# A change to a kernel

A Trainium2 kernel in raw Bass. Each change is traced through the code before it is run; then its result is given, and at the end why.

## The inputs

From the reference program:

~~~python
D_MODEL = 1024
BATCH = 1
SEQ = 512
DEPTH = 2
N_MIXERS = 2
N_LRU_LAYERS = (DEPTH + 1) // 2
N_FOX_LAYERS = DEPTH // 2
EPS = 1e-6
LRU_WIDTH = 1536
LRU_BLOCKS = 12
LRU_BLOCK_W = LRU_WIDTH // LRU_BLOCKS
CONV_WIDTH = 4
LRU_C = 8.0
FOX_HEADS = 16
FOX_HEAD_DIM = 64
FOX_WIDTH = FOX_HEADS * FOX_HEAD_DIM
Q_BLOCK = 128
NEG_INF = -1e30
D_CONV = D_MODEL
CONV_WIDTH_2 = 3
RET_HEADS = 4
RET_QK_DIM = 128
RET_V_DIM = 256
RET_QK = RET_HEADS * RET_QK_DIM
RET_V = RET_HEADS * RET_V_DIM
CHUNK = 128
ROPE_BASE = 10000.0
D_FF = 4 * D_MODEL
MAX_START = 1024
IN_SIZES = (D_CONV, D_CONV, D_CONV, RET_QK, RET_QK, RET_V, RET_V, D_MODEL, D_MODEL)
D_IN = 3 * D_CONV + 2 * RET_QK + 2 * RET_V + 2 * D_MODEL
_drawn_inputs = setup_inputs
def setup_inputs(seed=0):
    out = dict(first_inputs(seed))
    for name, value in second_inputs(seed + 1).items():
        if name != "x":
            out[name + "_2"] = value
    return out
def setup_inputs(seed=0):
    import zlib
    import numpy as np
    out = dict(_drawn_inputs(seed))
    spreads = {}
    factors = {'lru_ba': 8.0,
     'lru_bx': 8.0,
     'ret_norm_2': 7.135,
     'norm_final_2': 8.05,
     'norm_mlp_2': 3.457}
    for name, (base, spread) in spreads.items():
        noise = np.random.default_rng([zlib.crc32(name.encode()), seed]).standard_normal(out[name].shape)
        drawn = base * np.exp(spread * noise) if base else spread * noise
        out[name] = __import__('jax').numpy.asarray(drawn.astype(out[name].dtype))
    for name, factor in factors.items():
        out[name] = (out[name] * factor).astype(out[name].dtype)
    return out
~~~

## The kernel

This version passes the check below. Parts that the changes do not touch are left out, as marked.

~~~python
import math
from contextlib import ExitStack
import numpy as np
import concourse.bass as bass
from concourse import mybir
from concourse.alu_op_type import AluOpType as ALU
F32 = mybir.dt.float32
F32R = mybir.dt.float32r
BF16 = mybir.dt.bfloat16
I32 = mybir.dt.int32
ACT = mybir.ActivationFunctionType
AX_X = mybir.AxisListType.X
P = 128
SEQ = 512
# ... lines 15 to 22 left out
HEADS = 16
HD = 64
CONV2 = 3
RH = 4
# ... lines 27 to 32 left out
CB, CC, CU, CQ, CK, CV, CG, CGA, CGB = (int(v) for v in np.cumsum(
    [0, D, D, D, RH * RQK, RH * RQK, RH * RV, RH * RV, D]))
KT = 2
CW = KT * 512
RING = 4
AHEAD = 3
# ... lines 39 to 54 left out
K_IDENT = K_PICK + HEADS
K_MASK = K_IDENT + P
K_DECAY = K_MASK + P
K_COLS = K_DECAY + RH * SEQ
PARTS = 3
# ... lines 60 to 65 stand in the diff
ATANH = [1 / 13, 1 / 11, 1 / 9, 1 / 7, 1 / 5, 1 / 3]
def two_pi_parts():
    parts, rest = [], 2 * math.pi
    for _ in range(3):
        unit = 2.0 ** (math.floor(math.log2(rest)) - 7)
# ... lines 71 to 73 left out
class Step:
    def __init__(self, kind, chunks=0, turns=0, incs=None, **args):
        self.kind, self.chunks, self.turns, self.args = kind, chunks, turns, args
# ... lines 77 to 82 left out
        self.name, self.value, self.body = name, value, body
        self.count = 1
SPLIT = {"a_hi": 4, "a_lo": 4}
INCS = {
# ... lines 87 to 94 left out
    "lru_gate": {"act_out": 4},
    "gate_mul": {"vec": 4, **SPLIT},
    "residual": {},
# ... lines 98 to 124 left out
    def s(kind, chunks=0, turns=0, stats=False, **args):
# ... lines 126 to 139 left out
        return Step(kind, chunks, turns, incs, stats=stats, **args)
# ... lines 141 to 152 left out
        at = {"b": n // 2, "half": n % 2}
# ... lines 154 to 205 left out
def delta(item):
    if isinstance(item, Step):
        return step_delta(item)
    total = {k: 0 for k in COUNTED}
    for x in item.body:
        for k, v in delta(x).items():
            total[k] += v
    return {k: v * item.count for k, v in total.items()}
class Tally:
    def __init__(self):
        self.fixed = {k: 0 for k in COUNTED}
        self.loops = []
        self.mark = {}
        self.fresh_stats = False
        self.fresh_raw_sum = False
    def value(self, name, plus=0, times=1):
        out = times * self.fixed[name] + plus
        for _, var, per in self.loops:
            if per[name]:
                out = var * (times * per[name]) + out
        return out
    def var(self, name):
        return next(v for n, v, _ in reversed(self.loops) if n == name)
    def walk(self, eng, items, emit):
        for item in items:
            if isinstance(item, Step):
                before = dict(self.fixed)
                emit(item)
                assert self.fixed == before
                for k, v in step_delta(item).items():
                    self.fixed[k] += v
                continue
            if isinstance(item, Bind):
                self.loops.append((item.name, item.value, {k: 0 for k in COUNTED}))
                self.walk(eng, item.body, emit)
                self.loops.pop()
                continue
            per = delta(Loop("", 1, item.body))
            assert per["chunk"] % RING == 0 and per["turn"] % 2 == 0
            before = dict(self.fixed)
            with eng.Fori(0, item.count) as i:
                self.loops.append((item.name, i, per))
                self.walk(eng, item.body, emit)
                self.loops.pop()
            self.fixed = {k: before[k] + item.count * per[k] for k in COUNTED}
def build(nc, stream, xT, vecs, consts, positions, outT):
    steps = schedule()
    n_chunks = sum(delta(x)["chunk"] for x in steps)
    assert stream.shape[0] == n_chunks + AHEAD
    ctx = ExitStack()
    with ctx:
        def sb(name, shape, dt):
            return ctx.enter_context(nc.sbuf_tensor(name, shape, dt))
        def sem(name):
            return ctx.enter_context(nc.semaphore(name))
# ... lines 261 to 265 left out
        w_raw = sb("w_raw", [P, RING, CW], F32)
        w_hi = sb("w_hi", [P, RING, CW], F32R)
        w_lo = sb("w_lo", [P, RING, CW], F32R)
# ... lines 269 to 295 left out
        at = LT * SEQ + 4 * (SEQ + CONV1 - 1)
# ... lines 297 to 320 left out
        decay = area(A_TAIL, RH, SEQ)
        cos_t, sin_t = area(A_TAIL + RH * SEQ, SEQ), area(A_TAIL + RH * SEQ + SEQ, SEQ)
# ... lines 323 to 355 left out
        inputs_in = sem("inputs_in")
        vecs_in = sem("vecs_in")
        raw_half = sem("raw_half")
        hi_half = sem("hi_half")
        lo_half = sem("lo_half")
# ... lines 361 to 366 stand in the diff
        bank_ready = sem("bank_ready")
        evacuated = sem("evacuated")
        a_hi = sem("a_hi")
        a_lo = sem("a_lo")
        act_out = sem("act_out")
        vec = sem("vec")
        stats_ready = sem("stats_ready")
        sumsq_read = sem("sumsq_read")
        consts_ready = sem("consts_ready")
        rates_v = sem("rates_v")
        rates_a = sem("rates_a")
        norm_ready = sem("norm_ready")
        raw_sum_ready = sem("raw_sum_ready")
        raw_sum_read = sem("raw_sum_read")
        scores_ready = sem("scores_ready")
        max_ready = sem("max_ready")
        exp_ready = sem("exp_ready")
        probs_ready = sem("probs_ready")
        turned = sem("turned")
        turned_act = sem("turned_act")
        turned_vec = sem("turned_vec")
        o_ready = sem("o_ready")
        o_begun = sem("o_begun")
        o_copied = sem("o_copied")
        out_ready = sem("out_ready")
        stored = sem("stored")
        block = ctx.enter_context(nc.Block())
# ... lines 394 to 399 stand in the diff
        @block.sync
        def _(sp):
            def load_x(k):
                sp.dma_start(x[:, k, :], xT[k * P:(k + 1) * P, :]).then_inc(x_in[k], 16)
            load_x(0)
            sp.dma_start(w_raw[:, 0, 0:CW // 2], stream[0, :, 0:CW // 2]).then_inc(raw_half, 16)
            load_x(1)
            sp.dma_start(w_raw[:, 0, CW // 2:CW], stream[0, :, CW // 2:CW]).then_inc(raw_loaded[0], 16)
            for c in range(1, RING):
                sp.dma_start(w_raw[:, c, :], stream[c, :, :]).then_inc(raw_loaded[c], 16)
                load_x(2 * c)
                load_x(2 * c + 1)
# ... lines 412 to 425 stand in the diff
                sp.dma_start(outT[k * P:(k + 1) * P, :], x[:, k, :]).then_inc(stored, 16)
# ... lines 427 to 441 stand in the diff
            def begin_turn(plus=0):
                wait(pe, evacuated, T.value("turn", 4 * (plus - 1), 4))
                stats_bank_free()
                return 4 * ((T.fixed["turn"] + plus) % 2)
            def stats_bank_free():
                if T.fresh_stats:
                    pe.wait_ge(sumsq_read, T.value("stats"))
                    T.fresh_stats = False
            def raw_sum_bank_free():
# ... lines 451 to 456 stand in the diff
                in_one_bank = step.kind == "fk" and T.fixed["turn"] == T.mark["forget"] + 2
                wait(pe, evacuated, T.value("turn", -4 if in_one_bank else n + 1 - 8, 4))
            def product(step, tile, ready=None, tokens_out=False):
                part = step.args.get("part")
                set_ = 4 * (T.fixed["turn"] % 2)
                k_at = KT * step.args.get("done", step.chunks if part == "close" else 0)
                for c in range(step.chunks):
                    slot = (T.fixed["chunk"] + c) % RING
                    if step.args["stats"] and c == step.chunks - 1:
                        statistics(4 - set_)
                        T.fresh_stats = True
                    if step.args.get("rescale") and c == step.chunks - 1:
                        wait(pe, evacuated, T.value("turn", 0, 4))
                        pe.matmul(bank[4 - set_ + 2][:, :], ones[:, :], raw_sum, start=True, stop=True)\
                            .then_inc(raw_sum_ready, 1)
                        T.fresh_raw_sum = True
                    leading = T.fixed["chunk"] == 0 and c == 0
# ... lines 474 to 480 stand in the diff
                    for kt in range(KT):
                        k = k_at + KT * c + kt
                        if leading and kt == 0:
                            continue
                        if leading and kt == 1:
                            pe.wait_ge(lo_ready, 1)
# ... lines 487 to 490 left out
                        last = part != "open" and c == step.chunks - 1 and kt == KT - 1
                        for n in range(4):
# ... lines 493 to 499 left out
                            if tokens_out:
                                w = slice(kt * 512, kt * 512 + 512)
                                t = slice(n * P, n * P + P)
                                pe.matmul(out, a_h[:, t], w_hi[:, slot, w], start=first, stop=False)
                                pe.matmul(out, a_h[:, t], w_lo[:, slot, w], start=False, stop=False)
                                mm = pe.matmul(out, a_l[:, t], w_hi[:, slot, w], start=False, stop=last)
                            else:
                                w = slice(kt * 512 + n * P, kt * 512 + n * P + P)
                                pe.matmul(out, w_hi[:, slot, w], a_h, start=first, stop=False)
                                pe.matmul(out, w_hi[:, slot, w], a_l, start=False, stop=False)
                                mm = pe.matmul(out, w_lo[:, slot, w], a_h, start=False, stop=last)
                            if last:
                                mm.then_inc(bank_ready, 1)
                    if c < step.chunks - 1 or part == "open":
# ... lines 514 to 523 left out
            def first_tile():
# ... lines 525 to 532 left out
                for n in range(4):
                    pe.matmul(bank[n][:, :], w_lo[:, 0, n * P:n * P + P], h_hi[:, 0, :], start=False, stop=False)
# ... lines 535 to 543 left out
            def norm(step):
                if step.args["part"] == 0:
# ... lines 546 to 555 left out
            def fox_gate(step):
                of_h(step)
                if step.args["part"] == "close":
                    pe.wait_ge(o_copied, T.value("halves", 0, HEADS // 4))
            def conv(step):
                T.mark["xc", step.args["b"]] = T.value("a_lo", 4)
            def gate_mul(step):
                T.mark["y", step.args["b"], step.args.get("at", 0)] = T.value("a_lo")
            def gates(step):
                b, half = step.args["b"], step.args["half"]
# ... lines 566 to 572 stand in the diff
                    y = xc_slot(b, 2 * half + blk)
                    pe.matmul(bank[set_ + n][:, :], w_hi[:, slot, w], y_hi[:, y, :], start=True, stop=False)
                    pe.matmul(bank[set_ + n][:, :], w_hi[:, slot, w], y_lo[:, y, :], start=False, stop=False)
                    pe.matmul(bank[set_ + n][:, :], w_lo[:, slot, w], y_hi[:, y, :], start=False, stop=True)\
                        .then_inc(bank_ready, 1)
            def of_y(step):
                first = step.args.get("j", 0) == 0
                n_k = KT * step.chunks * (2 if "part" in step.args else 1)
                lru = step.args.get("k") == "lru"
                def slot(k):
                    if lru:
                        return 4 * step.args["b"] + k
                    return (8 + k if k < 4 else k - 4) if step.args.get("k") == "m" else k
# ... lines 586 to 594 left out
                        pe.wait_ge(a_lo, T.value("a_lo"))
                product(step, lambda k: (y_hi[:, slot(k), :], y_lo[:, slot(k), :]),
                        ready if step.kind == "residual" else all_ready)
            def forget(step):
                pe.wait_ge(consts_ready, CONSTS)
# ... lines 600 to 606 stand in the diff
                    out = bank[set_][:, :]
                    pe.matmul(out, w_hi[:, slot, w], h_hi[:, k, :], start=k == 0, stop=False)
                    pe.matmul(out, w_hi[:, slot, w], h_lo[:, k, :], start=False, stop=False)
                    mm = pe.matmul(out, w_lo[:, slot, w], h_hi[:, k, :], start=False, stop=k == DT - 1)
                mm.then_inc(bank_ready, 4)
                statistics(set_)
            def attention(step):
                half = T.var("half")
                def heads(count, plus=0):
                    return T.value("halves", plus, count * HEADS // 2)
                def scores(hh):
                    pe.wait_ge(vec, T.value("vec", 2 * (hh + 1) - HEADS))
                    for t in range(TT):
# ... lines 620 to 622 left out
                        q_cols = slice(t * P, n)
# ... lines 624 to 644 left out
                def value(pair, j):
                    for hh in (2 * pair, 2 * pair + 1):
                        rows = slice(HD * (hh % 2), HD * (hh % 2) + HD)
                        mm = pe.matmul(bank[7][rows, P * j:SEQ], v_tok[:, j, hh * HD:hh * HD + HD],
                                       probs_t(hh, j), start=j == 0, stop=j == TT - 1)
                    return mm
                def first_values(pair):
                    if pair:
                        pe.wait_ge(o_copied, T.value("halves", pair, HEADS // 4))
# ... lines 654 to 726 left out
            def prep(step):
                pe.wait_ge(consts_ready, MEMSETS)
                for _ in range(WARM):
                    pe.matmul(bank[7][:, 0:P], ones[:, :], ones[:, :], start=True, stop=True)
            kinds = {"prep": prep, "norm": norm, "x": of_h, "gates": gates, "lru_gate": of_h,
                     "residual": of_y, "forget": forget, "fq": of_h, "fk": of_h, "v": of_h,
                     "first_head": attention, "attention": attention, "last_turn": attention,
                     "last_head": attention, "fox_gate": fox_gate, "fold": nothing, "trig": nothing,
# ... lines 735 to 739 left out
            T.walk(pe, steps, lambda step: kinds[step.kind](step))
        def split_slots(T, step):
            for n in range(AHEAD, AHEAD + step.chunks):
                yield n, (T.fixed["chunk"] + n) % RING
        @block.scalar
        def _(act):
            T = Tally()
            A = nc.scalar
            part_before = [None]
            def split_ahead(step):
                opened = part_before[0] == "open"
# ... lines 751 to 756 stand in the diff
                        act.wait_ge(chunk_used, T.value("used", n - RING + 1))
                    loaded = 16 * ((T.fixed["chunk"] + n) // RING + 1)
# ... lines 759 to 765 stand in the diff
                    return
                if T.fixed["turn"] > 0:
                    wait(act, evacuated, T.value("turn", -4 if late else 0, 4))
                for s, name in ((vec, "vec"), (a_lo, "a_lo"), (act_out, "act_out"), (a_hi, "a_hi")):
                    wait(act, s, T.value(name, -4 if step.kind == "conv" and name == "act_out" else 0))
            def banks(n, plus=0):
                act.wait_ge(bank_ready, T.value("turn", 4 * plus + n + 1, 4))
            def statistics(step):
                act.wait_ge(stats_ready, T.value("stats", 1))
                set_ = 4 * (T.fixed["turn"] % 2)
                if step.kind != "forget":
                    set_ = 4 - set_
                folded = step.kind == "qk" and T.var("layer") == 0
                A.activation(rms[:, :], bank[set_ + 3][:, :], ACT.Sqrt, scale=1.0 / D,
                             bias=fold_eps if folded else eps_t[:, 0:1]).then_inc(sumsq_read, 1)
            def hi(n, src, slot):
                A.activation(y_hi[:, slot, :], src, ACT.Copy).then_inc(a_hi, 1)
            def prep(step):
                act.dma_start(vec_t[:, :], vecs).then_inc(vecs_in, 16)
                act.wait_ge(consts_ready, MEMSETS)
                A.activation(small[:, 79:80], eps_t[:, :], ACT.Copy)
                act.wait_ge(vecs_in, 16)
            def rates(step):
                act.wait_ge(consts_ready, CONSTS)
                act.wait_ge(rates_v, 1)
                A.activation(small[:, 0:LT], small[:, 0:LT], ACT.Exp, scale=-1.0).then_inc(rates_a, 1)
            def gain_column(step, k):
                g = step.args["gain"]
                if isinstance(g, int):
                    return vec_t[:, g + k:g + k + 1]
                base = V_LAYER + {"next": L_COLS + L_MIX, "mlp": L_MLP}[g] + k
                return vec_t[:, bass.ds(T.var("layer") * L_COLS + base, 1)]
            def norm(step):
                if T.fixed["turn"] == 0:
# ... lines 800 to 816 left out
            def first_norm(step):
# ... lines 818 to 821 left out
                def chunk(c):
                    cols = slice(CW // 2 if c == 0 else 0, CW)
                    act.wait_ge(raw_loaded[c], 16)
                    A.activation(w_hi[:, c, cols], w_raw[:, c, cols], ACT.Copy).then_inc(hi_ready, 1)
                if step.args["part"] == 0:
                    h(0)
                    act.wait_ge(raw_half, 16)
                    A.activation(w_hi[:, 0, 0:CW // 2], w_raw[:, 0, 0:CW // 2], ACT.Copy).then_inc(hi_half, 1)
# ... lines 830 to 847 left out
            def square(k, i, before=0):
                if i >= 2:
                    act.wait_ge(vec, T.value("vec", before + i - 1))
                A.activation(xsq[:, i % 2, :], x[:, k, :], ACT.Square).then_inc(act_out, 1)
            def taps(step):
                b = step.args["b"]
                for n in range(4):
# ... lines 855 to 857 left out
                    A.activation(xc[:, 4 * b + n, :], u_pad[:, n, CONV1 - 1:], ACT.Identity,
                                 scale=vec_t[:, col:col + 1], bias=vec_t[:, bias:bias + 1]).then_inc(act_out, 1)
# ... lines 860 to 872 left out
            def input_gate(step):
# ... lines 874 to 881 left out
                A.activation(g_t, g_t, ACT.Sqrt, scale=-1.0).then_inc(act_out, 1)
            def in_place(tile, func):
                for n in range(4):
                    act.wait_ge(evacuated, T.value("turn", n + 1, 4))
                    A.activation(tile(n), tile(n), func).then_inc(act_out, 1)
# ... lines 887 to 890 left out
            def lru_gate(step):
# ... lines 892 to 897 left out
            def q_hi_parts(step):
                for n in range(4):
                    act.wait_ge(evacuated, T.value("turn", n + 1, 4))
                    for s, rows in enumerate((slice(0, HD), slice(HD, P))):
                        A.activation(q_parts[rows, 2 * n + s, :], fq[rows, n, :], ACT.Copy).then_inc(act_out, 1)
            def k_hi_parts(step):
                for n in range(4):
                    act.wait_ge(evacuated, T.value("turn", n + 1, 4))
                    for s, rows in enumerate((slice(0, HD), slice(HD, P))):
                        for to in (slice(0, HD), slice(HD, P)):
                            A.activation(k_hi[to, 2 * n + s, :], fk[rows, n, :], ACT.Copy).then_inc(act_out, 1)
# ... lines 909 to 914 left out
            def log_sig(step):
                act.wait_ge(vec, T.value("vec", 2))
                A.activation(quarter(1), quarter(1), ACT.Exp, scale=-1.0).then_inc(act_out, 1)
# ... lines 918 to 921 left out
            def attention(step):
                def heads(count, plus=0):
                    return T.value("halves", plus, count * HEADS // 2)
                def exps(hh):
# ... lines 926 to 928 left out
                    for t in range(TT):
                        act.wait_ge(max_ready, heads(4, 4 * hh + t + 1))
                        at = P * t * (t + 1) // 2
                        A.activation(probs[:, hh % 2, at:at + P * (t + 1)], bank[t][:, 0:P * (t + 1)], ACT.Exp,
                                     scale=-1.0, bias=small[:, sm + 4 + t:sm + 5 + t],
                                     accum_out=small[:, sm + 8 + t:sm + 9 + t]).then_inc(exp_ready, 1)
                def copies(hh):
                    if hh >= 2:
                        act.wait_ge(o_begun, T.value("halves", hh // 2, HEADS // 4))
                    for j in range(2):
                        act.wait_ge(turned, heads(3, 3 * hh + j + 1))
                        A.activation(probs_t(hh, j), turned_bank(j)[:, 0:SEQ - P * j], ACT.Copy)\
# ... lines 941 to 950 left out
            def take_root():
                A.activation(rms_col[:, :], norm_banks(T)[0][:, 0:TT], ACT.Sqrt, scale=1.0 / D,
# ... lines 953 to 957 left out
            def fold(step):
                for i in range(DT // 2):
                    k = step.args["part"] * DT // 2 + i
                    added(i)
                    A.activation(h_hi[:, k, :], x[:, k, :], ACT.Copy, scale=fold_h[:, k:k + 1]).then_inc(a_hi, 1)
                    if i >= 2:
                        act.wait_ge(vec, T.value("vec", 2 * i - 2))
                    A.activation(xsq[:, i % 2, :], x[:, k, :], ACT.Square, scale=fold_sq[:, k:k + 1])\
                        .then_inc(act_out, 1)
                    A.activation(raw_sq[:, i % 2, :], x[:, k, :], ACT.Square).then_inc(act_out, 1)
            def residual(step):
                for i in range(DT // 2):
                    act.wait_ge(evacuated, T.value("turn", i + 1, 4))
                    A.activation(last_sq[:, i, :], x[:, DT // 2 + i, :], ACT.Square).then_inc(act_out, 1)
            def final(step):
# ... lines 973 to 978 stand in the diff
                A.activation(cos_t, area(1536, SEQ), ACT.Sin).then_inc(act_out, 1)
                act.wait_ge(vec, T.value("vec", 23))
                A.activation(fold_sq, fold_sq, ACT.Sqrt).then_inc(act_out, 1)
            def qk_step(step):
                vb = 1 + TT if step.args["stats"] else 0
                set_ = 4 * (T.fixed["turn"] % 2)
                for n in range(4):
# ... lines 986 to 988 left out
                    for a, b in ((0, RQK // 2), (RQK // 2, 0)):
                        A.activation(swap[a:a + RQK // 2, n % 2, :], bank[set_ + n][b:b + RQK // 2, :],
                                     ACT.Copy).then_inc(act_out, 1)
            def ret_out(step):
                act.wait_ge(vec, T.value("vec", TT + 6))
                A.activation(small[:, 72:76], small[:, 64:68], ACT.Sqrt, scale=1.0 / RV, bias=eps_t[:, 0:1])\
                    .then_inc(act_out, 1)
            def ret_turn(step):
                half = T.var("half")
# ... lines 998 to 1002 left out
            def gb_step(step):
                half = T.var("half")
                if step.args.get("rescale"):
                    act.wait_ge(raw_sum_ready, 1)
                    A.activation(raw_sum, bank[4 - 4 * (T.fixed["turn"] % 2) + 2][:, :], ACT.Sqrt, scale=1.0 / D,
                                 bias=eps_t[:, 0:1]).then_inc(raw_sum_read, 1)
                in_place(lambda n: m_t[:, half * 4 + n, :], ACT.Sigmoid)
            def ga_step(step):
                half = T.var("half")
# ... lines 1012 to 1022 left out
            def v_step(step):
                set_ = 4 * (T.fixed["turn"] % 2)
                to = v_tok if step.args["to"] == "fox" else rv
                for t in range(TT):
                    banks(t)
                    A.activation(to[:, t, :], bank[set_ + t][:, :], ACT.Copy, scale=rms_col[:, t:t + 1])\
# ... lines 1029 to 1031 left out
            kinds = {"prep": prep, "norm": norm, "x": x_step, "gates": gates, "lru_gate": lru_gate,
                     "taps": taps, "conv": conv, "input_gate": input_gate, "squares": squares,
                     "forget": forget, "log_sig": log_sig, "cumulate": cumulate, "residual": residual,
                     "first_head": attention, "attention": attention, "last_turn": attention,
                     "fox_gate": fox_gate, "fq": q_hi_parts, "fk": k_hi_parts,
                     "fold": fold, "trig": trig, "qk": qk_step, "ret_out": ret_out,
# ... lines 1038 to 1040 left out
            def emit(step):
                split_ahead(step)
                if step.kind == "residual" and not step.args.get("apart"):
                    return
                if step.kind in kinds and step.args.get("part") != "open":
                    join(step)
                    if step.args["stats"]:
                        statistics(step)
                    kinds[step.kind](step)
            T.walk(act, steps, emit)
        @block.vector
# ... lines 1052 to 1062 stand in the diff
                    wait(dve, evacuated, T.value("turn", -4 if late else 0, 4))
                for s, name in ((vec, "vec"), (a_lo, "a_lo"), (act_out, "act_out"), (a_hi, "a_hi")):
                    wait(dve, s, T.value(name, -4 if step.kind == "conv" and name == "act_out" else 0))
            def banks(n, plus=0):
                dve.wait_ge(bank_ready, T.value("turn", 4 * plus + n + 1, 4))
# ... lines 1068 to 1073 left out
            def the_bank(n):
                return bank[4 * (T.fixed["turn"] % 2) + n]
# ... lines 1076 to 1079 left out
            def split_lo(tile, slot, count=4):
                for n in range(count):
                    dve.wait_ge(a_hi, T.value("a_hi", n + 1))
                    V.tensor_tensor(y_lo[:, slot(n), :], tile(n), y_hi[:, slot(n), :].bitcast(F32),
                                    ALU.subtract).then_inc(a_lo, 1)
            def statistics(step):
# ... lines 1086 to 1090 left out
                for t in range(TT):
                    got(1 + t)
                    V.tensor_tensor_reduce(junk[:, :], rms[:, t * P:t * P + P], ident[:, :], 1.0, 0.0,
                                           ALU.mult, ALU.add, rms_col[:, t:t + 1]).then_inc(vec, 1)
# ... lines 1095 to 1101 left out
            def first_norm(step):
                def h(k):
                    lo_of_h(k, k % (DT // 2), gain_column(step, k))
                def add(k):
                    add_square(k, k % (DT // 2) + 1, k % (DT // 2))
                def chunk(c):
                    cols = slice(CW // 2 if c == 0 else 0, CW)
                    dve.wait_ge(hi_ready, c + 1)
                    V.tensor_tensor(w_lo[:, c, cols], w_raw[:, c, cols], w_hi[:, c, cols].bitcast(F32),
                                    ALU.subtract).then_inc(lo_ready, 1)
                if step.args["part"] == 0:
                    h(0)
                    dve.wait_ge(hi_half, 1)
                    V.tensor_tensor(w_lo[:, 0, 0:CW // 2], w_raw[:, 0, 0:CW // 2], w_hi[:, 0, 0:CW // 2].bitcast(F32),
                                    ALU.subtract).then_inc(lo_half, 1)
# ... lines 1117 to 1163 left out
            def lo_of_h(k, i, gain):
                dve.wait_ge(a_hi, T.value("a_hi", i + 1))
                V.scalar_tensor_tensor(out=h_lo[:, k, :], in0=x[:, k, :], scalar=gain,
                                       in1=h_hi[:, k, :].bitcast(F32), op0=ALU.mult,
                                       op1=ALU.subtract).then_inc(a_lo, 1)
# ... lines 1169 to 1192 left out
            def conv(step):
                b = step.args["b"]
                for tap in range(1, CONV1):
                    for n in range(4):
# ... lines 1197 to 1202 left out
                        V.scalar_tensor_tensor(out=xc[:, 4 * b + n, :], in0=u_pad[:, n, at:at + SEQ],
                                               scalar=vec_t[:, col:col + 1], in1=xc[:, 4 * b + n, :],
                                               op0=ALU.mult, op1=ALU.add).then_inc(vec, 1)
                split_lo(lambda n: xc[:, 4 * b + n, :], lambda n: xc_slot(b, n))
            def input_gate(step):
# ... lines 1208 to 1216 left out
                V.tensor_scalar(g_d, g_d, -1.0, 1.0, ALU.mult, ALU.add).then_inc(vec, 1)
            def scan(step):
# ... lines 1219 to 1221 left out
                for q in range(2):
                    V.tensor_tensor_scan(xc[:, blk + q, :], g_d[:, q, :], g_i[:, q, :], 0.0,
                                         ALU.mult, ALU.add).then_inc(vec, 1)
# ... lines 1225 to 1228 left out
            def lru_gate(step):
# ... lines 1230 to 1234 left out
            def residual(step):
                j = step.args["j"]
                for n in range(4):
# ... lines 1238 to 1240 left out
                    if step.args.get("apart") and n in (1, 2):
                        acted(n)
                        got(n - 1)
                        V.tensor_tensor(sumsq[:, :], sumsq[:, :], last_sq[:, n - 1, :], ALU.add).then_inc(vec, 1)
# ... lines 1245 to 1293 left out
            def fq_step(step):
# ... lines 1295 to 1298 left out
                for hh in range(HEADS // 2):
                    rows, other = own_rows(hh)
                    acted(hh + 1)
                    V.tensor_tensor(q_parts[other, hh, :], fq[rows, hh // 2, :], q_parts[rows, hh, :].bitcast(F32),
                                    ALU.subtract).then_inc(vec, 1)
            def fk_step(step):
                evacuate(lambda n: fk[:, n, :])
                for hh in range(HEADS // 2):
                    rows, other = own_rows(hh)
                    acted(2 * hh + 2)
                    for to in (rows, other):
                        V.tensor_tensor(k_lo[to, hh, :], fk[rows, hh // 2, :], k_hi[rows, hh, :].bitcast(F32),
                                        ALU.subtract).then_inc(vec, 1)
# ... lines 1312 to 1314 left out
            def attention(step):
# ... lines 1316 to 1340 left out
                def output(pair):
                    dve.wait_ge(o_ready, T.value("halves", pair + 1, HEADS // 4))
                    V.tensor_copy(fq[:, pair, :], bank[7][:, :]).then_inc(o_copied, 1)
# ... lines 1344 to 1347 left out
                if step.kind == "last_head":
                    output(HEADS // 4 - 1)
                    dve.wait_ge(o_copied, T.value("halves", HEADS // 4, HEADS // 4))
# ... lines 1351 to 1366 left out
            def fold(step):
                for i in range(DT // 2):
                    k = step.args["part"] * DT // 2 + i
                    lo_of_h(k, i, fold_h[:, k:k + 1])
                    for n, (to, square) in enumerate(((sumsq[:, :], xsq), (raw_sum, raw_sq))):
# ... lines 1372 to 1374 left out
                        else:
                            got(2 * i + n - 1)
                            V.tensor_tensor(to, to, square[:, k % 2, :], ALU.add).then_inc(vec, 1)
# ... lines 1378 to 1388 left out
            def trig(step):
# ... lines 1390 to 1395 left out
                dve.wait_ge(decay_in, 32)
# ... lines 1397 to 1417 left out
            def qk_step(step):
                vb = 1 + TT if step.args["stats"] else 0
                V.tensor_tensor(cos_r, cos_t, rms[:, :], ALU.mult).then_inc(vec, 1)
                V.tensor_tensor(sin_r, sin_t, rms[:, :], ALU.mult).then_inc(vec, 1)
                got(vb + 2)
                for n in range(4):
# ... lines 1424 to 1428 left out
                    V.tensor_tensor(qk[:, n, :], qk[:, n, :], swap[:, n % 2, :], ALU.add).then_inc(vec, 1)
# ... lines 1430 to 1438 left out
            def ret_out(step):
# ... lines 1440 to 1444 left out
                diff, mean, var = small[:, 56:60], small[:, 60:64], small[:, 64:68]
                got(TT)
                V.tensor_tensor(diff, parts[:, :, 1], parts[:, :, 4], ALU.subtract).then_inc(vec, 1)
                V.tensor_tensor(mean, parts[:, :, 1], parts[:, :, 4], ALU.add).then_inc(vec, 1)
                V.tensor_tensor(var, parts[:, :, 2], parts[:, :, 5], ALU.add).then_inc(vec, 1)
# ... lines 1450 to 1455 left out
                V.tensor_tensor(var, var, diff, ALU.add).then_inc(vec, 1)
# ... lines 1457 to 1459 left out
                for t in range(TT):
                    V.tensor_scalar(st[:, hh, t * RV:t * RV + RV], the_bank(t)[:, 0:RV],
                                    small[:, 60 + t:61 + t], small[:, 76 + t:77 + t],
                                    ALU.subtract, ALU.mult).then_inc(evacuated, 1)
# ... lines 1464 to 1506 left out
            def cb_step(step):
                half = T.var("half")
                for pair in range(2):
# ... lines 1510 to 1512 left out
                    for tap in range(CONV2):
                        for q in range(2):
# ... lines 1515 to 1520 left out
                            else:
                                got(vb + 2 * tap - 2 + q + 1)
                                V.scalar_tensor_tensor(out=tmp2[:, q, :], in0=z, scalar=col, in1=tmp2[:, q, :],
                                                       op0=ALU.mult, op1=ALU.add).then_inc(vec, 1)
# ... lines 1525 to 1533 left out
                    for q in range(2):
                        n = 2 * pair + q
                        dve.wait_ge(a_hi, T.value("a_hi", n + 1))
                        V.tensor_tensor(y_lo[:, half * 4 + n, :], tmp2[:, q, :],
                                        y_hi[:, half * 4 + n, :].bitcast(F32), ALU.subtract).then_inc(a_lo, 1)
            def merge(step):
# ... lines 1540 to 1544 left out
                for n in range(4):
                    read(n)
                    g = ga_t[:, 4 * j + n, :]
                    V.tensor_tensor(g, g, m_t[:, 4 * j + n, :], ALU.add).then_inc(vec, 1)
# ... lines 1549 to 1556 left out
            kinds = {"prep": prep, "norm": norm, "x": x_step, "lru_gate": lru_gate,
                     "residual": residual, "forget": forget, "log_sig": log_sig, "cumulate": cumulate, "fq": fq_step,
                     "fk": fk_step,
                     "first_head": attention, "attention": attention, "last_turn": attention,
                     "last_head": attention, "fox_gate": fox_gate, "fold": fold, "trig": trig,
                     "rates": rates, "gate_mul": gate_mul, "conv": conv, "input_gate": input_gate,
                     "scan": scan, "squares": squares,
                     "qk": qk_step, "ret_scores": ret_scores, "ret_out": ret_out, "ret_turn": ret_turn,
# ... lines 1565 to 1579 stand in the diff
    def group(w, columns, rows=None):
        w = w[rows] if rows is not None else w
        cols = np.concatenate([w[:, a:a + n] for a, n in columns], axis=1)
        return cols.reshape(-1, KT, P, 512).transpose(0, 2, 1, 3).reshape(-1, P, CW)
    out = []
    for kind, args in flat_order():
        b = args.get("b", 0)
        half = args.get("half", 0)
        layer = args.get("layer", 0)
        j = args.get("j", 0)
        rows = {"open": slice(0, D // 2), "close": slice(D // 2, D)}.get(args.get("part"))
        if kind == "fox_gate":
            rows = (slice(0, D // 4), slice(D // 4, D // 2), slice(D // 2, D))[args["done"]]
        if kind == "x":
            out.append(group(lru_w_in, [(512 * b, 512)], rows))
        elif kind == "gates":
            blocks = slice(4 * b + 2 * half, 4 * b + 2 * half + 2)
# ... lines 1597 to 1599 left out
        elif kind == "lru_gate":
            out.append(group(lru_w_in, [(LRU_W + 512 * b, 512)], rows))
        elif kind == "residual" and args["k"] == "lru":
            out.append(group(lru_w_out, [(512 * j, 512)], rows or slice(512 * b, 512 * b + 512)))
        elif kind == "residual" and "layer" not in args:
            out.append(group(fox_w_out, [(512 * j, 512)], rows))
        elif kind == "residual" and args["k"] == "m":
            out.append(group(w_o[layer], [(512 * j, 512)]))
        elif kind == "residual":
            q = args["quarter"]
            out.append(group(w_down[layer], [(512 * j, 512)], slice(1024 * q, 1024 * q + 1024)))
# ... lines 1611 to 1615 left out
        elif kind in ("fq", "fk", "fox_gate") or (kind == "v" and "layer" not in args):
# ... lines 1617 to 1620 left out
        elif kind in ("v", "g", "gb", "cc", "cu", "cb", "ga"):
# ... lines 1622 to 1633 left out
        for item in items:
# ... lines 1635 to 1684 left out
    args = [nc.dram_tensor(f"in_{k}", v.shape, mybir.dt.from_np(v.dtype), kind="ExternalInput").ap()
            for k, v in arrays.items()]
# ... lines 1687 to 1690 left out
~~~

## The check

Each version is built for the chip and then run in the instruction-level simulator with its race detector on. The run must end, and the outputs must be finite and agree with the reference within bounds. A version can fail by a data race, a semaphore race, a deadlock, NaN or inf, wrong values, a read of memory that it has not written, or a refusal by the build. The simulator fills memory that was never written with NaN and refuses most reads of bytes that still belong to an earlier tile.

## Change 1, to the kernel above

~~~diff
--- before.py
+++ after.py
@@ -60,6 +60,7 @@
 A_TAIL = 11276
 A_WORDS = A_TAIL + RH * SEQ + 2 * SEQ
 RATES_V = 16
+HALVED = 3
 MEMSETS, CONSTS = 4, 6
 WARM = 10
 MAGIC = float(1.5 * 2 ** 23)
@@ -361,6 +362,7 @@
         x_in = [sem(f"x_in{k}") for k in range(DT)]
         decay_in = sem("decay_in")
         raw_loaded = [sem(f"raw_loaded{i}") for i in range(RING)]
+        lo_in = [sem(f"lo_in{i}") for i in range(RING)]
         hi_ready = sem("hi_ready")
         lo_ready = sem("lo_ready")
         chunk_used = sem("chunk_used")
@@ -394,6 +396,8 @@
         def norm_banks(T):
             own = 4 * (T.fixed["turn"] % 2)
             return bank[own], bank[own + 1]
+        def adds(c):
+            return c // RING + (c % RING >= HALVED)
         def wait(eng, s, value):
             if not isinstance(value, int) or value > 0:
                 eng.wait_ge(s, value)
@@ -412,14 +416,20 @@
             sp.dma_start(pcol[:, :], consts[:, K_INVF:K_INVF + 2 + HEADS]).then_inc(inputs_in, 16)
             sp.dma_start(ident[:, :], consts[:, K_IDENT:K_IDENT + P]).then_inc(inputs_in, 16)
             sp.dma_start(junk[:, :], consts[:, K_MASK:K_MASK + P]).then_inc(inputs_in, 16)
-            rounds = (n_chunks + AHEAD) // RING
-            with sp.Fori(1, rounds) as r:
+            rounds = n_chunks // RING
+            for c in range(RING, 2 * RING):
+                if c - RING < HALVED:
+                    sp.wait_ge(lo_ready, c - RING + 1)
+                else:
+                    sp.wait_ge(lo_in[c % RING], 16 * adds(c - RING))
+                sp.dma_start(w_raw[:, c % RING, :], stream[c, :, :]).then_inc(raw_loaded[c % RING], 16)
+            with sp.Fori(2, rounds) as r:
                 for slot in range(RING):
-                    sp.wait_ge(lo_ready, r * RING + (slot - RING + 1))
+                    sp.wait_ge(lo_in[slot], r * 16 + 16 * (adds(slot) - 1))
                     sp.dma_start(w_raw[:, slot, :], stream[r * RING + slot, :, :])\
                         .then_inc(raw_loaded[slot], 16)
-            for c in range(rounds * RING, n_chunks + AHEAD):
-                sp.wait_ge(lo_ready, c - RING + 1)
+            for c in range(rounds * RING, n_chunks):
+                sp.wait_ge(lo_in[c % RING], 16 * adds(c - RING))
                 sp.dma_start(w_raw[:, c % RING, :], stream[c, :, :]).then_inc(raw_loaded[c % RING], 16)
             for k in range(DT):
                 sp.wait_ge(out_ready, k + 1)
@@ -427,15 +437,11 @@
             sp.wait_ge(stored, 16 * DT)
         @block.gpsimd
         def _(pool):
-            T = Tally()
-            for item in steps:
-                if isinstance(item, Step) and item.kind == "trig":
-                    pool.wait_ge(o_copied, HEADS // 2)
-                    pool.dma_start(decay, consts[:, K_DECAY:K_DECAY + RH * SEQ]
-                                   .rearrange("p (a b) -> p a b", a=RH)).then_inc(decay_in, 16)
-                    pool.dma_start(sin_t.bitcast(I32), positions.partition_broadcast(P)).then_inc(decay_in, 16)
-                for k, v in delta(item).items():
-                    T.fixed[k] += v
+            for c in range(HALVED, n_chunks):
+                slot = c % RING
+                pool.wait_ge(hi_ready, c + 1)
+                pool.dma_start(w_lo[:, slot, :].bitcast(F32), w_raw[:, slot, :], accum_op=ALU.add)\
+                    .then_inc(lo_in[slot], 16)
         @block.tensor
         def _(pe):
             T = Tally()
@@ -451,6 +457,15 @@
                 if T.fresh_raw_sum:
                     pe.wait_ge(raw_sum_read, 1)
                     T.fresh_raw_sum = False
+            def remainder_ready(plus=0):
+                at = T.fixed["chunk"] + plus
+                if not T.loops and at < HALVED:
+                    pe.wait_ge(lo_ready, at + 1)
+                    return
+                done = 16 * adds(at)
+                for _, var, per in T.loops:
+                    done = var * (16 * per["chunk"] // RING) + done
+                pe.wait_ge(lo_in[at % RING], done)
             def bank_free(step, n):
                 if T.fixed["turn"] < 2:
                     return
@@ -474,7 +489,7 @@
                     if leading:
                         first_tile()
                     else:
-                        pe.wait_ge(lo_ready, T.value("chunk", c + 1))
+                        remainder_ready(c)
                     if step.args.get("apart") and c == step.chunks - 1:
                         bank_by_bank(slot, set_, [tile(k_at + KT * c + kt) for kt in range(KT)])
                         continue
@@ -566,7 +581,7 @@
                 slot = T.fixed["chunk"] % RING
                 set_ = begin_turn()
                 pe.wait_ge(a_lo, T.mark["xc", b])
-                pe.wait_ge(lo_ready, T.value("chunk", 1))
+                remainder_ready()
                 for n in range(4):
                     blk, which = n // 2, n % 2
                     w = slice((2 * which + blk) * P, (2 * which + blk) * P + P)
@@ -600,7 +615,7 @@
                 T.mark["forget"] = T.fixed["turn"]
                 set_ = begin_turn()
                 slot = T.fixed["chunk"] % RING
-                pe.wait_ge(lo_ready, T.value("chunk", 1))
+                remainder_ready()
                 for k in range(DT):
                     h_ready(k)
                     w = slice(k * P, k * P + P)
@@ -751,6 +766,8 @@
                 if step.chunks:
                     part_before[0] = step.args.get("part")
                 for n, slot in split_slots(T, step):
+                    if T.fixed["chunk"] + n >= n_chunks and not T.loops:
+                        continue
                     if n == RING - 1 and not opened:
                         wait(act, bank_ready, T.value("turn", 0, 4))
                     else:
@@ -759,7 +776,8 @@
                     for _, var, per in T.loops:
                         loaded = var * (16 * per["chunk"] // RING) + loaded
                     act.wait_ge(raw_loaded[slot], loaded)
-                    A.activation(w_hi[:, slot, :], w_raw[:, slot, :], ACT.Copy).then_inc(hi_ready, 1)
+                    A.activation(w_hi[:, slot, :], w_raw[:, slot, :], ACT.Copy)
+                    A.activation(w_lo[:, slot, :], w_raw[:, slot, :], ACT.Copy, scale=-1.0).then_inc(hi_ready, 1)
             def join(step):
                 late = step.args.get("beside") or step.kind in ("taps", "norm", "squares", "fold", "final")
                 if T.fixed["turn"] == 0 and step.kind == "norm":
@@ -973,6 +991,10 @@
                 act.wait_ge(norm_ready, 1)
                 take_root()
             def trig(step):
+                act.wait_ge(o_copied, HEADS // 2)
+                act.dma_start(decay, consts[:, K_DECAY:K_DECAY + RH * SEQ]
+                              .rearrange("p (a b) -> p a b", a=RH)).then_inc(decay_in, 16)
+                act.dma_start(sin_t.bitcast(I32), positions.partition_broadcast(P)).then_inc(decay_in, 16)
                 act.wait_ge(vec, T.value("vec", 10))
                 A.activation(sin_t, area(1024, SEQ), ACT.Sin, scale=pcol[:, 1:2]).then_inc(act_out, 1)
                 act.wait_ge(vec, T.value("vec", 19))
@@ -1052,11 +1074,6 @@
         def _(dve):
             T = Tally()
             V = nc.vector
-            def split_ahead(step, which=slice(None)):
-                for n, slot in list(split_slots(T, step))[which]:
-                    dve.wait_ge(hi_ready, T.value("chunk", n + 1))
-                    V.tensor_tensor(w_lo[:, slot, :], w_raw[:, slot, :], w_hi[:, slot, :].bitcast(F32),
-                                    ALU.subtract).then_inc(lo_ready, 1)
             def join(step):
                 late = step.args.get("beside") or step.kind in ("taps", "norm", "squares", "fold", "final")
                 if T.fixed["turn"] > 0:
@@ -1565,15 +1582,11 @@
                      "g": g_step, "gb": gb_step, "ret_proj": ret_proj, "cc": cc_step, "cu": cu_step,
                      "cb": cb_step, "ga": ga_step, "merge": merge, "up": up, "final": final}
             def emit(step):
-                closing = step.args.get("part") == "close" and step.kind in ("x", "lru_gate", "residual")
-                split_ahead(step, slice(0, step.chunks - 1 if closing else None))
                 if step.kind in kinds and step.args.get("part") != "open":
                     join(step)
                     if step.args["stats"]:
                         statistics(step)
                     kinds[step.kind](step)
-                if closing:
-                    split_ahead(step, slice(step.chunks - 1, None))
             T.walk(dve, steps, emit)
 def order_of_weights(lru_w_in, lru_wa, lru_wx, lru_w_out, fox_w_in, fox_w_out, w_in, w_conv_out,
                      w_ret_out, w_o, w_up, w_down):
~~~

### Trace

1. Hunks in order.
 - `HALVED = 3`: the number of chunks whose remainder the vector engine still makes.
 - `lo_in[0..3]`: four new semaphores.
 - `adds(c)`: the count of accumulating DMAs into slot c % 4 up to chunk c.
 - sync: chunks 4 to 7 loaded explicitly, then `Fori(2, rounds)`, then a tail. It gates on `lo_in` and ends at `n_chunks`, not `n_chunks + AHEAD`.
 - gpsimd: the decay and positions loads leave. `w_lo += w_raw` DMAs enter for c in 3..n_chunks-1.
 - tensor: `remainder_ready` replaces the `lo_ready` waits in product, gates and forget.
 - scalar: skips chunks past the end outside loops, writes `w_lo` with scale -1, and issues the decay and positions DMAs in trig.
 - vector: `split_ahead` is removed.

2. Arithmetic. The second ACTIVATE writes -raw into the F32R tile, so it stores -hi if rounding is symmetric in sign. The DMA adds raw and leaves raw - hi, which is what the vector subtract produced. ScalarE computes in fp32, and scale -1 is exact. The values agree.

3. Legality of the DMA. Accumulating DMAs belong to the gpsimd path by the Trainium skill's DMA page, and this one is issued there. Source F32 and destination `bitcast(F32)` have one dtype, so no cast arises. Both are [128, 1024], and each element is named once. Whether the builder objects to an F32R matmul operand last written through an F32 view is something the Trainium skill does not say.

4. First trips. `first_norm` handles chunks 0 to 2: `hi_ready` reaches 3 and `lo_ready` reaches 3, as `hi_ready, c + 1` and `split_slots` starting at `AHEAD` imply. Chunk 3: scalar waits raw_loaded[3] >= 16, writes `w_hi` and `w_lo`, and `hi_ready` becomes 4. Pool waits 4 and adds, so lo_in[3] = 16. Tensor waits 16*adds(3) = 16. Chunk 4: sync waits lo_ready >= 1 and raw_loaded[0] becomes 32. Pool waits hi_ready 5, lo_in[0] = 16, and adds(4) = 1. The counts match.

5. Sync loop. At r = 2, slot 0, chunk 8 overwrites chunk 4: the wait is 32 + 16*(0-1) = 16, which is adds(4)*16. Slot 3, chunk 11 overwrites 7: the wait is 32, and adds(7) = 2. At r = 10, slot 2: 144, while chunk 38 has adds 9, giving 144. The tail uses adds(c-4) directly. The previous reader of `w_raw` is the accumulate, and it follows both ACTIVATEs, so the reload is ordered.

6. Does a slot's semaphore mix two DMAs in flight? The accumulate of c+4 needs scalar's write of c+4, which waits on `chunk_used` or `bank_ready`. Tensor reaches those only after the full `lo_in` value for c. One DMA per semaphore is outstanding, so partial increments cannot mix.

7. `w_hi` now has no increment of its own. The increment is on the following ACTIVATE. ScalarE is strict FIFO per the PSUM page of the Trainium skill, and the long pipelined DMA stands between it and tensor's read. Tensor reads `w_hi` only after `lo_in`. Nothing printed contradicts this order.

8. Inside loops `remainder_ready` adds var*16*per/4. `per["chunk"] % RING == 0` is asserted, so the slot is stable. A Bind adds a zero term and leaves `done` right. Chunks 0 to 2 inside a Bind would take the wrong branch, but the leading steps belong to the first projection, where `first_tile` handles chunk 0.

9. Decay and positions. Scalar waits o_copied >= 8 and issues both DMAs before its first `vec` wait. Vector waits `decay_in, 32`. Scalar's join depends only on earlier work, so no cycle forms. The destination bytes were gated by the same `o_copied` value, and the join adds further waits.

10. Vector's removed block carried `hi_ready` waits and `lo_ready` increments. Every later reader of `lo_ready` printed is at or below 3: sync at 1..3, tensor at most 3, and the leading tile at 1. None is left stranded.

11. The end of the stream. Scalar's `split_ahead` at a step handles chunks fixed+3 to fixed+chunks+2. For the last weighted step those include n_chunks, n_chunks+1 and n_chunks+2. Sync formerly loaded them and now stops at `range(rounds * RING, n_chunks)`. Only this skips them:
 `if T.fixed["chunk"] + n >= n_chunks and not T.loops: continue`.
 Is `T.loops` empty there?

12. `walk` pushes onto `T.loops` for a Bind as well as for a Loop: `self.loops.append((item.name, item.value, {k: 0 ...}))`. In a Bind, `T.fixed` is exact, yet the guard is off. In a true loop of two or more trips, `T.fixed` holds first-trip values, so the comparison fails and the last trip is not skipped either.

13. Which wraps the last residual? The schedule is left out. The printed uses point to an enclosing name: `T.var("layer") == 0` compares a plain number, which suits Bind("layer", 0 or 1). `gain_column` also takes `T.var("layer")`, and `order_of_weights` takes `layer` for `w_down[layer]`. The last weighted steps are that down projection, so they probably stand inside the layer binding. An explicit `layer=1` argument at top level is possible and would close the matter.

14. If bound, let n_chunks % 4 = m. Scalar waits raw_loaded[m] >= 16*(n_chunks//4 + 1). Loads into that slot give 16*(n_chunks//4). The wait never passes. Scalar stops inside `split_ahead`, before the last residual's squares or `final`. Vector then waits on `act_out`, `out_ready` never rises, and sync waits for ever.

15. Weighing. The ring counts, the accumulate and the moved loads close on printed lines. The tail does not: its skip holds only when no Bind or Loop is open, and the printed uses of `layer` suggest one is. The forecast is a hang of the scalar engine on a chunk never loaded. The residual doubt is the unseen schedule. If the last steps are unbound, the riskiest access is the accumulate into `w_lo`, closed by `pool.wait_ge(hi_ready, c + 1)` and tensor's `lo_in` wait.

Verdict before the run: it deadlocks (chance of passing: 45 in 100).

### Result

The version deadlocked.

~~~text
DeadlockException: Deadlock detected!
simulate(): machine quiescent with 42 timeline(s) still parked — deadlock:
  core 0 I-10709: parked on SemWait { wait: SyncWait { sync_type: semaphore, id: 129, ant_name: Some("act_out"), wait_mode: sem_ge_imm, wait_value: Some(281), wait_reg: None }, receive_overhead_ns: 29 }
  core 0 I-127: parked on SemWait { wait: SyncWait { sync_type: semaphore, id: 149, ant_name: Some("out_ready"), wait_mode: sem_ge_imm, wait_value: Some(1), wait_reg: None }, receive_overhead_ns: 0 }
  core 0 I-14113: parked on SemWait { wait: SyncWait { sync_type: semaphore, id: 117, ant_name: Some("raw_loaded3"), wait_mode: sem_ge_imm, wait_value: Some(1552), wait_reg: None }, receive_overhead_ns: 8 }
[cut]
~~~

## Trying a fix

Steps 11 to 14 found it: `raw_loaded3` awaits 1552 = 16 * 97, chunk 387, which likely equals `n_chunks`. The immediate wait points to a Bind, so zero chunk counts must not disable the skip. `remainder_ready` repeats the slip; both tests now ask for real loops. The message is cut.

~~~diff
--- before.py
+++ after.py
@@ -460,5 +460,5 @@
             def remainder_ready(plus=0):
                 at = T.fixed["chunk"] + plus
-                if not T.loops and at < HALVED:
+                if at < HALVED and not any(per["chunk"] for _, _, per in T.loops):
                     pe.wait_ge(lo_ready, at + 1)
                     return
@@ -767,5 +767,5 @@
                     part_before[0] = step.args.get("part")
                 for n, slot in split_slots(T, step):
-                    if T.fixed["chunk"] + n >= n_chunks and not T.loops:
+                    if T.fixed["chunk"] + n >= n_chunks and not any(per["chunk"] for _, _, per in T.loops):
                         continue
                     if n == RING - 1 and not opened:
~~~

A Bind carries zeros, so `T.fixed` is exact and the three chunks past the end are skipped. A loop holds a multiple of four chunks, so none can start after the step that first reaches the end. `hi_ready` still reaches `n_chunks`, all that gpsimd asks for. The remaining risk is a race or wrong value hidden by the hang, around the ACTIVATE into `w_hi` without its own increment or the accumulate into `w_lo`. Chance of passing: 79 in 100.

The patched version passed the check.

The pass confirms that the skip was disabled where the message parked. It does not show the `remainder_ready` hunk to be needed, since no run tested it alone, and the patched version was not run on a chip. The patch cures the fault: scalar no longer asks for chunks that sync leaves unloaded. It takes back no part of the change. The schedule is left out, but the pass shows that a `Bind` encloses the step. The patched skip differs from the old one only where something is in `T.loops` and every entry counts no chunk, and a `Loop` around a step that splits chunks would count them.

## Why change 1 failed

The deciding rule, from the code, is that every awaited count needs its increments. Before the change, sync's tail ran to `n_chunks + AHEAD`, so scalar's look-ahead past the last weighted step always found its loads and needed no skip.

The debugging page of the Trainium skill names unsatisfiable semaphore waits as a cause of hangs, so a chip would hang too (not run).

The trace in hindsight. The forecast was right. Step 12 decided it by noticing that a `Bind` fills `T.loops`; step 14 turned that into the wait that parks.

Recounted: step 5's 144 for chunk 38 and 32 for chunk 11 hold, as do step 4's counts.

Step 13 was a guess over the left-out schedule. The message shows that the skip did not fire, its immediate wait speaks for a `Bind` and against a `Fori` register, and the patch's pass bears the `Bind` out. Sync's parked wait for `out_ready` at 1 comes after its last load, so no further load was to come. The patched version's pass settles, for the check only, step 3's doubt about an F32R tile written through an F32 view; it keeps that accumulate.

To carry over. When a producer's prefetch tail is cut, walk the consumer's look-ahead at the last steps, and check that its skip condition holds in every enclosing scope there, name-only bindings such as `Bind` included.
